# A change to a kernel

A Trainium2 kernel in raw Bass. Each change is traced through the code before it is run; then its result is given, and at the end why.

## The inputs

From the reference program:

~~~python
D_MODEL = 2048
BATCH = 1
SEQ = 256
DEPTH = 1
A_HEADS = 16
A_KV_HEADS = 4
A_HEAD_DIM = 64
A_GROUP = A_HEADS // A_KV_HEADS
WINDOW = 128
A_BLOCK = 128
A_Q_WIDTH = A_HEADS * A_HEAD_DIM
A_KV_WIDTH = A_KV_HEADS * A_HEAD_DIM
N_BUCKETS = 32
MAX_DISTANCE = 128
B_HEADS = 4
B_KEY_DIM = 128
B_VAL_DIM = 256
B_QK_WIDTH = B_HEADS * B_KEY_DIM
B_V_WIDTH = B_HEADS * B_VAL_DIM
B_GATE_RANK = 16
B_GATE_TAU = 16.0
B_CHUNK = 64
D_FF = -(-(8 * D_MODEL) // (3 * 256)) * 256
EPS = 1e-6
NEG_INF = -1e30
IN_SPLITS = (A_Q_WIDTH, A_KV_WIDTH, A_KV_WIDTH,
             B_QK_WIDTH, B_QK_WIDTH, B_V_WIDTH, B_GATE_RANK, B_V_WIDTH,
             D_MODEL, D_MODEL)
IN_WIDTH = sum(IN_SPLITS)
CHUNK = 64
Q_BLOCK = 128
CONV_WIDTH = 1024
CONV_K = 3
MLA_HEADS = 16
Q_LORA = 512
KV_LORA = 512
QK_NOPE = 128
QK_ROPE = 64
V_HEAD = 128
MLA_WIDTH = MLA_HEADS * V_HEAD
ROPE_THETA = 10000.0
MEM_TOKENS = 256
MEM_HEADS = 4
MEM_HEAD_DIM = 256
MEM_WIDTH = MEM_HEADS * MEM_HEAD_DIM
def setup_inputs(seed=0):
    out = dict(first_inputs(seed))
    for name, value in second_inputs(seed + 1).items():
        if name != "x":
            out[name + "_2"] = value
    return out
def setup_inputs(seed=0):
    import zlib
    import numpy as np
    out = dict(_drawn_inputs(seed))
    spreads = {}
    factors = {'norm_mix_g': 3.198,
     'sinks': 20.586,
     'b_gate': 3.283,
     'gla_norm_g': 7.158,
     'norm_ffn_g': 3.615,
     'norm_g_2': 4.453,
     'mla_q_norm_g_2': 39.067,
     'mla_kv_norm_g_2': 45.684,
     'mla_qn_nope_g_2': 40.134,
     'mla_qn_rope_g_2': 56.894,
     'mla_kn_nope_g_2': 42.416,
     'mla_kn_rope_g_2': 60.505,
     'mem_norm_g_2': 36.856,
     'mem_qn_g_2': 38.818,
     'mem_kn_g_2': 44.351}
    for name, (base, spread) in spreads.items():
        noise = np.random.default_rng([zlib.crc32(name.encode()), seed]).standard_normal(out[name].shape)
        drawn = base * np.exp(spread * noise) if base else spread * noise
        out[name] = __import__('jax').numpy.asarray(drawn.astype(out[name].dtype))
    for name, factor in factors.items():
        out[name] = (out[name] * factor).astype(out[name].dtype)
    return out
~~~

## The kernel

This version passes the check below. Parts that the changes do not touch are left out, as marked.

~~~python
from contextlib import ExitStack, contextmanager
import numpy as np
import concourse.bass as bass
from concourse import mybir
ALU = mybir.AluOpType
ACT = mybir.ActivationFunctionType
AX = mybir.AxisListType
F32 = mybir.dt.float32
F32R = mybir.dt.float32r
I32 = mybir.dt.int32
P = 128
S = 256
T = S // P
D = 2048
KT = D // P
CW = 512
# ... lines 17 to 55 left out
GRAN = 1024
RAW, SPL = 8, 4
BIASW = 384
BCOPY = 16
def shape_constants():
# ... lines 61 to 71 left out
    at, cols, o = {}, [], 0
    for name, a in parts.items():
        a = np.asarray(a, np.float32)
        at[name] = (o, a.shape[1])
        o += a.shape[1]
        cols.append(a)
    return at, np.ascontiguousarray(np.concatenate(cols, 1))
# ... lines 79 to 89 left out
class Count:
    def __init__(self):
        self.n, self.i, self.stride = 0, None, 0
    def at(self, k=0):
        v = self.n + k
        return v if self.i is None else v + self.i * self.stride
    def next(self, by=1):
        self.n += by
        return self.at()
    def rounds(self, size, k=0):
        v = (self.n + k) // size
        return v if self.i is None else v + self.i * (self.stride // size)
    def slot(self, size, k=0):
        assert self.stride % size == 0
        return (self.n + k) % size
# ... lines 105 to 108 left out
        for c, by in counts.items():
            c.i, c.stride = i, by
        yield i
        for c, by in counts.items():
            assert c.n - starts[c] == by, (c.n - starts[c], by)
    for c, by in counts.items():
        c.i, c.stride, c.n = None, 0, starts[c] + n * by
def need(eng, sem, value):
    if isinstance(value, int) and value <= 0:
        return
    eng.wait_ge(sem, value)
class Chunk:
    def __init__(self, name, x, x0, kts, per, w, weight, col, step=0):
        self.name, self.x, self.x0, self.kts, self.per, self.w = name, x, x0, kts, per, w
        self.stacked = name in STACKED
        self.weight, self.col, self.step = weight, col, step
        self.grans = kts // per
STACKED = ("glow", "kr")
def segments():
    def one(name, x, x0, kts, weight, col, w=CW, per=2):
        return (name, 1, [Chunk(name, x, x0, kts, per, w, weight, col)])
# ... lines 130 to 132 left out
    out += [one("qa", "A", 0, KT, "w_in", C1["qa"]), one("qa", "A", 0, KT, "w_in", C1["qa"] + CW)]
    out += [one("kva", "A", 0, KT, "w_in", C1["ka"])]
    out += [one("qb", "A", 0, KT, "w_in", C1["qb"]), one("kb", "A", 0, KT, "w_in", C1["kb"])]
    out += [one("vb", "A", 0, KT, "w_in", C1["vb"] + k * CW) for k in range(2)]
    out += [one("ob", "A", 0, KT, "w_in", C1["ob"] + k * CW) for k in range(2)]
    out += [one("glow", "A", 0, KT, "w_in", C1["glow"], w=RANK, per=16)]
    for ks in ((0, 1, 2), (3,)):
        out += [one("gate_a", "A", 0, KT, "w_in", C1["ga"] + k * CW) for k in ks]
        out += [one("proj_a", "B", 0, 8, "w_proj_a", k * CW) for k in ks]
    out += [pairs("gate_b", "A", 0, KT, "w_in", C1["gb"]), *(one("proj_b", "B", 8, 8, "w_proj_b", k * CW) for k in range(4))]
    out += [one("w_out", "A", 0, KT, "w_out", k * CW) for k in range(4)]
    out += [("ffn_up", FF // CW, [Chunk("ffn_gate", "B", 0, KT, 2, CW, "w_ffn_gate", 0, CW),
                                  Chunk("ffn_up", "B", 0, KT, 2, CW, "w_ffn_up", 0, CW)])]
    out += [one("mem_k", "A", 0, KT, "w_mem_kv_2", k * CW) for k in range(2)]
    out += [one("mem_v", "A", 0, KT, "w_mem_kv_2", EH * ED + k * CW) for k in range(2)]
    out += [("ffn_down", 2, [Chunk("ffn_down", "B", 0, FT, 1, GRAN, "w_ffn_down", 0, GRAN)])]
    for h in range(2):
        out += [one("ez", "A", 0, KT, "w_in_2", C2["ez"] + h * CW), one("eq", "A", 0, KT, "w_in_2", C2["eq"] + h * CW)]
        out += [one("ge", "A", 0, KT, "w_in_2", C2["ge"] + k * CW) for k in (2 * h, 2 * h + 1)]
    out += [pairs("mem_out", "B", 8, 8, "w_mem_out_2", 0)]
    out += [one("cq", "A", 0, KT, "w_in_2", C2["cq"])]
    out += [one("kr", "A", 0, KT, "w_in_2", C2["kr"], w=DR, per=8)]
    out += [one("ckv", "A", 0, KT, "w_in_2", C2["ckv"])]
    for h in range(2):
        for n in ("cg", "u", "bg", "cz"):
            out += [one(n, "A", 0, KT, "w_in_2", C2[n] + h * CW)]
    mla = []
    for k in range(4):
        mla += [Chunk("uq", "B", 8, 4, 2, 384, "w_uq_2", k * 384, 4 * 384), Chunk("ukv", "B", 12, 4, 2, CW, "w_ukv_2", k * CW, 4 * CW)]
        j = k // 2
        if k % 2 == 0:
            mla += [Chunk("mz", "A", 0, KT, 2, CW, "w_in_2", C2["mz"] + j * CW, 2 * CW)]
        else:
            mla += [Chunk("gc", "A", 0, KT, 2, CW, "w_in_2", C2["gc"] + j * CW, 2 * CW),
                    Chunk("conv_out", "B", 0, 8, 2, CW, "w_conv_out_2", j * CW, 2 * CW)]
    out += [("mla", 2, mla)]
    out += [one("gm", "A", 0, KT, "w_in_2", C2["gm"] + k * CW) for k in range(4)]
    out += [one("mla_out", "B", 0, KT, "w_mla_out_2", k * CW) for k in range(4)]
    out += [one("w_o", "A", 0, KT, "w_o_2", k * CW) for k in range(4)]
    return out
FIRST = ("ob", "gate_a", "gate_b")
GATED = {"ob": "silu", "gate_a": "sigmoid", "ge": "sigmoid", "mz": "silu", "gc": "sigmoid", "gm": "sigmoid"}
# ... lines 175 to 181 stand in the diff
    SEG = segments()
    ALL = [(c, k) for _, n, cs in SEG for k in range(n) for c in cs]
    with ExitStack() as ctx:
        def sb(name, shape, dt=F32):
            return ctx.enter_context(nc.sbuf_tensor(name, shape, dt))
        def sem(name):
            return ctx.enter_context(nc.semaphore(name))
        raw = sb("raw", [P, RAW, GRAN])
        w_hi = sb("w_hi", [P, SPL, GRAN], F32R)
        w_lo = sb("w_lo", [P, SPL, GRAN], F32R)
        w_hi32 = w_hi[:].bitcast(F32)
        XH = {n: sb(f"x_hi_{n}", [P, KT, S], F32R) for n in "AB"}
        XL = {n: sb(f"x_lo_{n}", [P, KT, S], F32R) for n in "AB"}
        xres = sb("xres", [P, T, D])
# ... lines 196 to 250 left out
        silz = area(32, 16).rearrange("p (k t n) -> p k t n", k=4, t=T)
# ... lines 252 to 280 left out
        def cols(x, k):
            return x[:, k] if len(x.shape) == 4 else x[:, :, k * CW:(k + 1) * CW]
        acc = [ctx.enter_context(nc.psum_tensor(f"acc{i}", [P, T, 512], F32)) for i in range(2)]
        bankt = ctx.enter_context(nc.psum_tensor("banks", [P, 4, 512], F32))
        landed = [sem(f"landed{i}") for i in range(RAW)]
        hi_done, lo_done = sem("hi_done"), sem("lo_done")
        w_used = sem("w_used")
        acc_free = [sem("acc_free0"), sem("acc_free1")]
        unit_src, unit_done, unit_free = sem("unit_src"), sem("unit_done"), sem("unit_free")
# ... lines 290 to 295 stand in the diff
        b_in, b_row, b_ready = sem("b_in"), sem("b_row"), sem("b_ready")
        gla_in, mem_in, fin_in = sem("gla_in"), sem("mem_in"), sem("fin_in")
        squares_done = sem("squares_done")
        x_split, ff_split, part_done = sem("x_split"), sem("ff_split"), sem("part_done")
        scored = sem("scored")
        stored = sem("stored")
        out_ready = sem("out_ready")
        block = ctx.enter_context(nc.Block())
        def weight_src(c, g, i):
            w = ap[c.weight]
            col = c.col if c.step == 0 else c.col + i * c.step
            v = w.rearrange("(k p) n -> p k n", p=P)[:, g * c.per:(g + 1) * c.per, :]
            return v[:, :, bass.ds(col, c.w)]
        @block.sync
        def _(sp):
            def x_quarter(k):
                sp.dma_start(cols(xres, k), cols(ap["x"].rearrange("(t p) n -> p t n", p=P), k)).then_inc(x_in[k], 16)
            def constants():
                sp.dma_start(cst[:, P:], ap["const"][:, P:]).then_inc(c_in, 16)
                o = 0
                for nm, rows in GAINS[1:]:
                    sp.dma_start(grow[o:o + rows, :], ap[nm].rearrange("(r p) -> r p", p=P)).then_inc(g_in, 16)
                    o += rows
                sp.dma_start(onehot, ap["onehot"]).then_inc(b_in, 16)
                sp.dma_start(rel_b, ap["rel_bias"]).then_inc(b_in, 16)
                sp.dma_start(bmask, ap["bias_mask"]).then_inc(b_in, 16)
                sp.dma_start(sinks[:], ap["sinks"].rearrange("(a n) -> a n", a=1).to_broadcast([P, AH])).then_inc(small_in, 16)
                sp.dma_start(rope_g[:, 0, :], ap["mla_qn_rope_g_2"].rearrange("(a n) -> a n", a=1).to_broadcast([P, DR])).then_inc(small_in, 16)
# ... lines 324 to 330 stand in the diff
                    need(sp, lo_done, G.at(1 - RAW))
                    s = G.slot(RAW)
# ... lines 333 to 338 stand in the diff
                        constants()
                def body(i):
                    for c in chunks:
                        for g in range(c.grans):
                            granule(c.per * c.w, weight_src(c, g, i), c.per)
                if n <= 2:
                    for i in range(n):
                        body(i)
                else:
                    with engine_loop(sp, n, {G: sum(c.grans for c in chunks)}) as i:
                        body(i)
                if name == "kva":
                    sp.wait_ge(b_ready, 16)
                    for q in range(0, P, BCOPY):
                        shifted = bass.AP(scratch.tensor, P - 1 - q, [[BIASW, BCOPY], [P * (BIASW + 1), AH], [1, 2 * P]])
                        sp.dma_start(bias_t[q:q + BCOPY], shifted).then_inc(b_ready, 16)
            for k in range(3):
                sp.wait_ge(out_ready, k + 1)
                sp.dma_start(out.rearrange("(t p) n -> p t n", p=P)[:, :, k * CW:(k + 1) * CW],
                             xres[:, :, k * CW:(k + 1) * CW]).then_inc(stored, 16)
            for t in range(T):
                sp.wait_ge(out_ready, 4 + t)
                sp.dma_start(out[t * P:(t + 1) * P, 3 * CW:], xres[:, t, 3 * CW:]).then_inc(stored, 16)
            sp.wait_ge(stored, 16 * 5)
        @block.tensor
        def _(pe):
            G, C, U, XS = Count(), Count(), Count(), Count()
            mm = pe.matmul
            def granule(c, g, bank, first_k=0, last_k=None):
                pe.wait_ge(lo_done, G.at(1))
                s = G.slot(SPL)
                per, w = c.per, c.w
                hi = w_hi[:, s, 0:per * w].rearrange("p (k n) -> p k n", k=per)
                lo = w_lo[:, s, 0:per * w].rearrange("p (k n) -> p k n", k=per)
                for k in range(per):
                    kt = g * per + k
                    for t in range(T):
                        xh = XH[c.x][:, c.x0 + kt, t * P:(t + 1) * P]
                        xl = XL[c.x][:, c.x0 + kt, t * P:(t + 1) * P]
                        o = acc[bank][:, t, 0:w]
                        mm(o, xh, hi[:, k, :], start=(kt == first_k), stop=False)
                        mm(o, xh, lo[:, k, :], start=False, stop=False)
                        last = mm(o, xl, hi[:, k, :], start=False, stop=(kt == (last_k or c.kts) - 1))
                last.then_inc(w_used, 1)
                G.n += 1
            def stacked(c):
                w = c.w
                o = acc[C.slot(2)][:, 0, 0:S]
                for g in range(c.grans):
                    pe.wait_ge(lo_done, G.at(1))
                    both = w_hi[:, G.slot(SPL), 0:2 * c.per * w].rearrange("p (k n) -> p k n", k=c.per)
                    for k in range(c.per):
                        kt = g * c.per + k
                        mm(o[0:2 * w], both[:, k, :], XH["A"][:, kt, :], start=(kt == 0), stop=False, skip_group_check=True)
                        last = mm(o[0:w], both[:, k, 0:w], XL["A"][:, kt, :], start=False, stop=(kt == KT - 1), skip_group_check=True)
                    last.then_inc(w_used, 1)
                    G.n += 1
# ... lines 396 to 418 left out
            def back(k):
                for c, g in behind[0:k]:
                    if g == 0:
                        need(pe, acc_free[C.slot(2)], C.rounds(2))
                        if c.name in late:
                            late.remove(c.name)
                            activations()
                    if c.stacked:
                        stacked(c)
                    else:
                        granule(c, g, C.slot(2))
                    if g == c.grans - 1:
                        C.next()
                del behind[0:k]
# ... lines 433 to 435 left out
            def unit(fill, taken=False):
                pe.wait_ge(unit_src, U.at(1))
                if taken:
                    pe.wait_ge(unit_free, U.at())
                need(pe, unit_free, U.at(-3))
                u = U.slot(4)
                last = fill(bankt[:, u, :], stage[:, u, :])
                last.then_inc(unit_done, 1)
                U.n += 1
# ... lines 445 to 457 left out
            def turn_from(v, c0):
                def fill(b, s):
                    for k in range(2):
                        for t in range(T):
                            last = tr(b[:, (2 * k + t) * P:(2 * k + t + 1) * P], v[:, t, c0 + k * P:c0 + (k + 1) * P])
                    return last
                return fill
            def turn_quarter(v):
                unit(turn_from(v, 0))
                unit(turn_from(v, 256))
            def with_turn(c, v, waits=()):
                need(pe, acc_free[C.slot(2)], C.rounds(2))
                for g in range(c.grans):
                    if g in waits:
                        activations()
                    if g == 2:
                        turn_quarter(v)
                    granule(c, g, C.slot(2))
                C.n += 1
            def product_and_turn(name, total, into):
                one(name)
                for k in range(3):
                    with_turn(next_one(name), cols(total, k))
                with_turn(next_one(into), cols(total, 3), (0, 2, 4, 6))
            def turn_x(k):
                pe.wait_ge(x_in[k], 16)
                turn_quarter(cols(xres, k))
# ... lines 485 to 491 stand in the diff
            for g in range(c.grans):
                activations()
                granule(c, g, C.slot(2))
                if g in (0, 2, 4):
                    turn_x(g // 2 + 1)
            C.n += 1
            pe.wait_ge(c_in, 16)
# ... lines 499 to 565 left out
            for h in range(BH):
# ... lines 567 to 571 left out
                def products(ns, h=h):
                    def fill(bk, s):
                        for j, n in enumerate(ns):
# ... lines 575 to 601 left out
            for k in range(3):
                with_turn(next_one("w_out"), cols(xres, k))
            with_turn(chunks[0], cols(xres, 3), (0, 2, 4, 6))
            chunk(chunks[1])
            def ffn_pair(mem=None):
# ... lines 607 to 609 left out
                if mem is None:
                    chunk(chunks[1])
                else:
                    with_turn(chunks[1], cols(memx, mem))
# ... lines 614 to 632 left out
            def down_step(o, k, s, quarters, first, last):
                for t in range(T):
                    xh, xl = XH["B"][:, k, t * P:(t + 1) * P], XL["B"][:, k, t * P:(t + 1) * P]
                    for q in quarters:
                        hi, lo = w_hi[:, s, q * CW:(q + 1) * CW], w_lo[:, s, q * CW:(q + 1) * CW]
                        mm(o[q][t], xh, hi, start=first, stop=False)
                        mm(o[q][t], xh, lo, start=False, stop=False)
                        ins = mm(o[q][t], xl, hi, start=False, stop=last)
                return ins
            def down_pass(o, part):
                for j in range(FG):
                    FS.n += 1
                    pe.wait_ge(ff_split, FS.n)
                    if part and j in (2, 3):
                        turn_quarter(cols(xres, j - 2))
                    b = 4 * ((part * FG + j) % 2)
                    end = j == FG - 1
                    for k in range(2 if part and end else 4):
                        pe.wait_ge(lo_done, G.at(1))
                        down_step(o, b + k, G.slot(SPL), (0, 1), j == 0 and k == 0, end and k == 3).then_inc(w_used, 1)
                        G.n += 1
                if part:
                    pe.wait_ge(lo_done, G.at(2))
                    down_step(o, b + 2, G.slot(SPL), (0,), False, False)
                    down_step(o, b + 3, G.slot(SPL, 1), (0,), False, True).then_inc(part_done, 1)
                    for k in (2, 3):
                        down_step(o, b + k, G.slot(SPL), (1,), False, k == 3).then_inc(w_used, 1)
                        G.n += 1
# ... lines 661 to 664 left out
            down_pass([[acc[C.slot(2, q)][:, t, :] for t in range(T)] for q in range(2)], 1)
            C.n += 2
            def first_mem_gate(c):
                need(pe, acc_free[C.slot(2)], C.rounds(2))
                for g in range(c.grans):
                    if g in (0, 2, 4, 6):
                        activations()
                    if g in (2, 3):
                        turn_quarter(cols(xres, g))
                    granule(c, g, C.slot(2))
                C.n += 1
            for h2 in range(2):
# ... lines 677 to 688 left out
                for hh, h in enumerate(heads):
# ... lines 690 to 700 left out
                for hh, h in enumerate(heads):
# ... lines 702 to 723 left out
            def with_pair(name, at, more=None, v=None):
                c = find(name)
                need(pe, acc_free[C.slot(2)], C.rounds(2))
                for g in range(c.grans):
                    if g == at:
                        if v is None:
                            unit(turn_pair)
                            unit(turn_pair)
                        else:
                            turn_quarter(v)
# ... lines 734 to 752 left out
            for h in range(2):
# ... lines 754 to 756 left out
                turn_quarter(cgt)
# ... lines 758 to 760 left out
            def mla_pair(ks, uq, ukv, *others, turn=False):
                chunk(uq)
                chunk(ukv)
                if turn:
                    turn_quarter(side2)
# ... lines 766 to 783 left out
                for h, t, o in both:
                    rows = slice(h * DR, (h + 1) * DR)
# ... lines 786 to 802 left out
                            for k in range(t + 1):
                                last = mm(o, work[:, 1024 + h * 384 + (t + k) * P:1024 + h * 384 + (t + k + 1) * P],
                                          kvv[:, k, h * DV:(h + 1) * DV], start=(k == 0), stop=(k == t))
                    return last
                unit(fill, taken=True)
            for k in range(4):
                o = 7 * (k % 2)
                mla_pair(MLA_BACK[0], *chunks[o:o + 3])
# ... lines 811 to 819 stand in the diff
            for _ in range(2):
                one("w_o")
            c = next_one("w_o")
            first = c.grans - 2
            need(pe, acc_free[C.slot(2)], C.rounds(2))
            for g in range(first):
                granule(c, g, C.slot(2))
            pe.wait_ge(lo_done, G.at(2))
            for t in range(T):
                for g in range(2):
                    hi, lo = (w[:, G.slot(SPL, g), :].rearrange("p (k n) -> p k n", k=c.per) for w in (w_hi, w_lo))
                    for k in range(c.per):
                        kt = (first + g) * c.per + k
                        xh, xl = XH[c.x][:, kt, t * P:(t + 1) * P], XL[c.x][:, kt, t * P:(t + 1) * P]
                        o = acc[C.slot(2)][:, t, :]
                        mm(o, xh, hi[:, k, :], start=False, stop=False)
                        mm(o, xh, lo[:, k, :], start=False, stop=False)
                        last = mm(o, xl, hi[:, k, :], start=False, stop=(kt == KT - 1))
                last.then_inc(part_done, 1)
        class Walk:
            def __init__(self, eng):
                self.eng = eng
                self.G, self.E, self.C, self.U, self.R = Count(), Count(), Count(), Count(), Count()
                self.next, self.part = 0, 0
            def split_next(self, most=SPL):
# ... lines 845 to 874 left out
            def back(self, k):
                n = min(SPL - self.lead, self.most)
                if len(self.finished) > 1 or (self.finished and self.behind and self.behind[0].grans < SPL):
                    while self.finished:
                        self.take(self.finished.pop(0))
                self.ahead(n)
                while self.finished:
                    self.take(self.finished.pop(0))
                self.most -= n
                self.lead += n - k
                assert self.lead >= 0
                for _ in range(k):
                    self.left -= 1
                    if self.left == 0:
                        self.finished.append(self.behind.pop(0))
                        self.left = self.behind[0].grans if self.behind else 0
            def back_end(self):
# ... lines 892 to 894 left out
                if self.most:
                    while (self.next, self.part) != (self.after, self.head(self.after - 1, SPL)):
# ... lines 897 to 899 left out
            def slot(self, k=0):
                return stage[:, self.U.slot(4, k), :]
        @block.scalar
        def _(act):
# ... lines 904 to 909 left out
            def split(c):
                s, r, n = W.G.slot(SPL), W.G.slot(RAW), c.per * c.w
                act.wait_ge(landed[r], (W.G.rounds(RAW) + 1) * 16)
                need(act, w_used, W.G.at(1 - SPL))
                if c.stacked:
                    hi = w_hi[:, s, 0:2 * n].rearrange("p (k d n) -> p k d n", d=2, n=c.w)[:, :, 0, :]
                    ins = act.activation(hi, raw[:, r, 0:n].rearrange("p (k n) -> p k n", n=c.w), ACT.Copy)
                else:
                    ins = act.activation(w_hi[:, s, 0:n], raw[:, r, 0:n], ACT.Copy)
                ins.then_inc(hi_done, 1)
                W.G.n += 1
            W.split = split
            def split_unit(dst, kt, gain=None):
                act.wait_ge(unit_done, W.U.at(1))
                b = W.bank()
                act.wait_ge(act_req, W.R.at(1))
                if gain is None:
                    ins = act.activation(XH[dst][:, kt:kt + 2, :].rearrange("p k s -> p (k s)"), b, ACT.Copy)
                else:
                    for k in range(2):
                        ins = act.activation(XH[dst][:, kt + k, :], b[:, k * S:(k + 1) * S], ACT.Copy,
                                             scale=gcol[:, gain + k:gain + k + 1])
                ins.then_inc(act_done, 1)
                W.R.next()
                W.U.n += 1
            def norm_split(dst, kt0, kts, gain):
                for p in range(kts // 2):
                    split_unit(dst, kt0 + 2 * p, gain + 2 * p)
            def product_and_turn(dst, gain=None):
                for k in range(4):
                    plain()
                    W.some(1)
                    for p in range(2):
                        split_unit(dst, 4 * k + 2 * p, None if gain is None else gain + 4 * k + 2 * p)
# ... lines 944 to 948 left out
            def half_tanh(dst, c):
                a = acc[W.C.slot(2)]
                half = r_half if c.name == "ffn_gate" else r_two_half if c.name in SECOND else r_one_half
                assert half is not r_one_half or c.name in FIRST
# ... lines 953 to 968 left out
            def gated(*into):
                for dst in into or (None,):
                    W.split_next()
                    if dst is None:
# ... lines 973 to 991 left out
            places = [cols(merged1, k) for k in range(3)]
# ... lines 993 to 995 left out
            for k, ahead in enumerate((2, 2, 2, 1)):
                for kt in (4 * k, 4 * k + 2):
                    split_unit("A", kt, GCOL["norm_mix_g"] + kt)
                W.ahead(ahead)
            def x_squares(ks):
                for k in ks:
                    for t in range(T):
# ... lines 1003 to 1008 stand in the diff
            skip_units(1)
            act.wait_ge(b_row, 1)
            copies = bass.AP(scratch.tensor, 0, [[P * (BIASW + 1), AH], [BIASW + 1, BCOPY], [1, BIASW]])
            act.dma_start(copies, bias_row.unsqueeze(1).to_broadcast([AH, BCOPY, BIASW])).then_inc(b_ready, 16)
            skip_units(1)
            plain()
            skip_units(4)
# ... lines 1016 to 1021 left out
            for g in range(AKV):
                for b in range(T):
# ... lines 1024 to 1042 left out
                    act.activation(XH["B"][:, 2 * g:2 * g + 2, b * P:(b + 1) * P],
# ... lines 1044 to 1076 left out
            for h in range(BH):
# ... lines 1078 to 1085 left out
                split_unit("B", 8 + 2 * h)
            W.back_end()
            gated(cols(merged1, 3))
            plain()
            gated(*(cols(side1, k) for k in range(4)))
            product_and_turn("A")
            act.dma_start(memx, ap["mem_2"].rearrange("(t p) n -> p t n", p=P)).then_inc(mem_in, 16)
            product_and_turn("B", GCOL["norm_ffn_g"])
            def ffn_pass(units=2, mem=None):
# ... lines 1095 to 1097 left out
                if mem is not None:
                    for kt in (4 * mem, 4 * mem + 2):
                        split_unit("A", kt, GCOL["mem_norm_g_2"] + kt)
# ... lines 1101 to 1116 left out
            def hidden_split(j):
# ... lines 1118 to 1121 left out
                for k in range(4):
                    ins = act.activation(XH["B"][:, b + k, :], ffT[:, o + k, :], ACT.Copy)
# ... lines 1124 to 1133 left out
            for j in range(FG + 1, 2 * FG):
                hidden_split(j)
                W.ahead(4)
                if j in (FG + 2, FG + 3):
                    for kt in (4 * (j - FG - 2), 4 * (j - FG - 2) + 2):
                        split_unit("A", kt, GCOL["norm_final_g"] + kt)
# ... lines 1140 to 1143 left out
            for k in (2, 3):
                for kt in (4 * k, 4 * k + 2):
                    split_unit("A", kt, GCOL["norm_final_g"] + kt)
                for t in range(T):
                    ins = act.activation(squared[:, k - 2, t, :], xres[:, t, k * CW:(k + 1) * CW], ACT.Square,
# ... lines 1149 to 1151 left out
            places += [cols(merged2, k) for k in range(4)]
            for h2 in range(2):
                gated()
                W.split_next(SPL - 1)
                act.wait_ge(w_used, W.E.at(this().grans))
                act.activation(eq_squares, acc[W.C.slot(2)][:], ACT.Square).then_inc(squares_done, 1)
# ... lines 1158 to 1169 left out
                for hh in range(2):
                    act.wait_ge(act_req, W.R.at(1))
                    for t in range(T):
                        o, k = slice(t * 256, (t + 1) * 256), 2 * hh + t
# ... lines 1174 to 1181 left out
                for hh in range(2):
                    split_unit("B", 8 + 4 * h2 + 2 * hh)
                W.back_end()
            plain(4)
            def conv_split(h):
                for p in range(2):
                    act.wait_ge(act_req, W.R.at(1))
                    kt = 4 * h + 2 * p
                    act.activation(XH["B"][:, kt:kt + 2, :].rearrange("p k s -> p (k s)"), cvT[h][:, p * 512:(p + 1) * 512],
# ... lines 1191 to 1196 left out
            for p in range(2):
                split_unit("B", 8 + 2 * p, GCOL["mla_q_norm_g_2"] + 2 * p)
            plain()
            W.more()
            for p in range(2):
                split_unit("B", 12 + 2 * p, GCOL["mla_kv_norm_g_2"] + 2 * p)
# ... lines 1203 to 1227 left out
            def mla_pair(i, pr):
# ... lines 1229 to 1231 left out
                a = acc[W.C.slot(2)]
# ... lines 1233 to 1241 left out
                kv4 = acc[W.C.slot(2)][:].rearrange("p t (h n) -> p t h n", h=2)
# ... lines 1243 to 1261 left out
                    evac_unit(work[:, 1024 + h * 384:1024 + (h + 1) * 384], 384)
                W.ahead(4)
                W.back_end()
                skip_units(1)
            for i in range(2):
                for pr in range(4):
                    mla_pair(i, pr)
# ... lines 1269 to 1277 stand in the diff
            plain(4)
        @block.vector
        def _(dve):
            W = Walk(dve)
            V = Count()
            XS = Count()
            SRC, REQ, SQ = Count(), Count(), Count()
            def split(c):
                s, r, n = W.G.slot(SPL), W.G.slot(RAW), c.per * c.w
                dve.wait_ge(hi_done, W.G.at(1))
                if c.stacked:
                    both = "p (k d n) -> p k d n"
                    ins = dve.tensor_tensor(w_hi[:, s, 0:2 * n].rearrange(both, d=2, n=c.w)[:, :, 1, :],
                                            raw[:, r, 0:n].rearrange("p (k n) -> p k n", n=c.w),
                                            w_hi32[:, s, 0:2 * n].rearrange(both, d=2, n=c.w)[:, :, 0, :], ALU.subtract)
                else:
                    ins = dve.tensor_tensor(w_lo[:, s, 0:n], raw[:, r, 0:n], w_hi32[:, s, 0:n], ALU.subtract)
                ins.then_inc(lo_done, 1)
                W.G.n += 1
# ... lines 1297 to 1301 left out
            TT, TS, STT, CP = dve.tensor_tensor, dve.tensor_scalar, dve.scalar_tensor_tensor, dve.tensor_copy
# ... lines 1303 to 1305 left out
            def rsqrt(n, dim):
# ... lines 1307 to 1311 left out
                for _ in range(3):
                    TT(q, y, y, ALU.mult).then_inc(step, 1)
                    dve.wait_ge(step, V.next())
                    STT(q, q, -0.5, ms, ALU.mult, ALU.mult).then_inc(step, 1)
                    dve.wait_ge(step, V.next())
                    STT(y, q, 1.5, y, ALU.add, ALU.mult).then_inc(step, 1)
# ... lines 1318 to 1344 left out
            def turn_and_split(dst, kt0, kts, gain, fill, back=()):
                n, lag = kts // 2, 2
                for p in range(n + lag):
# ... lines 1348 to 1353 left out
                    if p >= lag:
                        low_part(dst, kt0 + 2 * (p - lag), None if gain is None else gain + 2 * (p - lag), asked=not back)
# ... lines 1356 to 1358 left out
            def low_part(dst, kt, gain=None, asked=False):
                if not asked:
                    ask_high()
                dve.wait_ge(unit_done, W.U.at(1))
                b = W.bank()
                dve.wait_ge(act_done, W.R.next())
                hi, lo = XH[dst], XL[dst]
                if gain is None:
                    TT(lo[:, kt:kt + 2, :].rearrange("p k s -> p (k s)"), b,
                            hi[:, kt:kt + 2, :].rearrange("p k s -> p (k s)").bitcast(F32), ALU.subtract).then_inc(unit_free, 1)
                    dve.wait_ge(unit_free, W.U.next())
                else:
                    for k in range(2):
                        ins = STT(lo[:, kt + k, :], b[:, k * S:(k + 1) * S], gcol[:, gain + k:gain + k + 1],
                                  hi[:, kt + k, :].bitcast(F32), ALU.mult, ALU.subtract)
                    ins.then_inc(unit_free, 1)
                    dve.wait_ge(unit_free, W.U.next())
# ... lines 1376 to 1385 left out
            def turned_quarter(dst, k, gain=None, meanwhile=None):
# ... lines 1387 to 1393 left out
                for p in range(2):
                    kt = 4 * k + 2 * p
                    low_part(dst, kt, None if gain is None else gain + kt, asked=True)
                activations()
            def product_and_turn(dst, total, side):
                for k in range(4):
                    take_add_times(cols(total, k), cols(side, k))
# ... lines 1401 to 1403 left out
            def ask_tanh(c):
                dve.wait_ge(w_used, W.E.next(c.grans))
                a = acc[W.C.slot(2)]
# ... lines 1407 to 1411 left out
            def take_scaled(dst, by):
                W.split_next()
                dve.wait_ge(w_used, W.E.next(this().grans))
                a = acc[W.C.slot(2)]
# ... lines 1416 to 1429 left out
            def take_silu(dst, c=None):
                if c is None:
# ... lines 1432 to 1435 left out
                STT(dst, etmp[:], 1.0, a[:], ALU.add, ALU.mult).then_inc(acc_free[W.C.slot(2, -1)], 1)
                dve.wait_ge(acc_free[W.C.slot(2, -1)], W.C.rounds(2, 1))
            def take_times(dst):
                W.split_next()
                dve.wait_ge(w_used, W.E.next(this().grans))
                a = acc[W.C.slot(2)]
                W.C.next()
                wait_gate()
                STT(dst, dst, 1.0, a[:], ALU.add, ALU.mult).then_inc(acc_free[W.C.slot(2, -1)], 1)
                dve.wait_ge(acc_free[W.C.slot(2, -1)], W.C.rounds(2, 1))
            def take_add_times(dst, side):
                W.split_next()
                dve.wait_ge(w_used, W.E.next(this().grans))
                a = acc[W.C.slot(2)]
                W.C.next()
                wait_gate()
                STT(side, side, 1.0, a[:], ALU.add, ALU.mult).then_inc(acc_free[W.C.slot(2, -1)], 1)
# ... lines 1453 to 1455 left out
            def take_add(dst):
                W.split_next()
                dve.wait_ge(w_used, W.E.next(this().grans))
                a = acc[W.C.slot(2)]
                W.C.next()
                STT(dst, a[:], 0.5, dst, ALU.mult, ALU.add).then_inc(acc_free[W.C.slot(2, -1)], 1)
                dve.wait_ge(acc_free[W.C.slot(2, -1)], W.C.rounds(2, 1))
            def take(c):
# ... lines 1464 to 1468 left out
                a = acc[W.C.slot(2)]
                W.C.next()
                if c.name in GATED:
# ... lines 1472 to 1474 left out
                    STT(into, etmp[:], 1.0, a[:], ALU.add, ALU.mult).then_inc(acc_free[W.C.slot(2, -1)], 1)
                elif c.name == "conv_out":
                    side, total = into
                    wait_gate()
                    STT(side, side, 1.0, a[:], ALU.add, ALU.mult).then_inc(acc_free[W.C.slot(2, -1)], 1)
# ... lines 1480 to 1483 left out
                elif c.name in TIMES:
                    wait_gate()
                    STT(into, into, 1.0, a[:], ALU.add, ALU.mult).then_inc(acc_free[W.C.slot(2, -1)], 1)
# ... lines 1487 to 1494 left out
            dve.sem_inc(unit_src, 1 + KT // 2)
            SRC.n += 1 + KT // 2
# ... lines 1497 to 1500 left out
            dve.sem_inc(act_req, KT // 2)
            REQ.n += KT // 2
            W.next, W.part = 1, 0
            W.ahead(1)
            for k, ahead in enumerate((2, 2, 2, 1)):
                for kt in (4 * k, 4 * k + 2):
                    low_part("A", kt, GCOL["norm_mix_g"] + kt, asked=True)
# ... lines 1508 to 1511 left out
            def other_gains():
# ... lines 1513 to 1515 left out
                two = gcol[:, GCOL["norm_final_g"]:GCOL["norm_final_g"] + KT]
                TT(two, two, gcol[:, GCOL["norm_g_2"]:GCOL["norm_g_2"] + KT], ALU.mult).then_inc(step, 1)
                dve.wait_ge(step, V.next())
            def take_queries():
                dve.wait_ge(w_used, W.E.next(this().grans))
                a = acc[W.C.slot(2)]
# ... lines 1522 to 1564 left out
            a = acc[W.C.slot(2)]
# ... lines 1566 to 1652 left out
            for t in range(T):
                dve.wait_ge(unit_done, W.U.at(1))
                z = etmp[:, t, :]
                STT(z, W.bank(), r_one[:, t:t + 1], b_gate, ALU.mult, ALU.add).then_inc(unit_free, 1)
# ... lines 1657 to 1659 left out
                STT(gtmp[:, t, :], loga[:, t, :], -2.0, z, ALU.mult, ALU.add).then_inc(step, 1)
# ... lines 1661 to 1670 left out
            for t in range(T):
# ... lines 1672 to 1679 left out
                STT(qb[:, t, :], qb[:, t, :], float(BK) ** -0.5, gtmp[:, 0, :], ALU.mult, ALU.mult).then_inc(unit_free, 1)
# ... lines 1681 to 1713 left out
            for h in range(BH):
# ... lines 1715 to 1728 left out
                STT(state[:, 1, :], state[:, 0, :], dec[:, h * 4 + 1:h * 4 + 2], odd[:, 0:BV], ALU.mult, ALU.add).then_inc(step, 1)
                dve.wait_ge(step, V.next())
                STT(state[:, 2, :], state[:, 1, :], dec[:, h * 4 + 2:h * 4 + 3], even[:, BV:2 * BV], ALU.mult, ALU.add).then_inc(unit_free, 2)
# ... lines 1732 to 1817 left out
            for k, (shift, add) in enumerate(((0.0, 0.0), (0.25, TWO_PI / 4))):
# ... lines 1819 to 1822 left out
                STT(tmp, turns, -c1, ang, ALU.mult, ALU.add).then_inc(step, 1)
                dve.wait_ge(step, V.next())
                STT(tmp, turns, -c2, tmp, ALU.mult, ALU.add).then_inc(step, 1)
                dve.wait_ge(step, V.next())
                STT(tmp, turns, -c3, tmp, ALU.mult, ALU.add).then_inc(step, 1)
# ... lines 1828 to 1883 left out
            def hidden_split(j, meanwhile=None):
                if j >= 2:
                    dve.wait_ge(w_used, W.G.at(-4))
# ... lines 1887 to 1933 left out
            def add_part(k):
                a = acc[W.C.slot(2)]
                W.C.next()
                TT(cols(xres, k), a[:], cols(xres, k), ALU.add).then_inc(acc_free[W.C.slot(2, -1)], 1)
# ... lines 1938 to 1942 left out
            dve.wait_ge(part_done, 1)
# ... lines 1944 to 1984 left out
            for h2 in range(2):
# ... lines 1986 to 1990 left out
                W.split_next(SPL - 1)
                W.E.next(this().grans)
                a = acc[W.C.slot(2)]
# ... lines 1994 to 2046 left out
                for hh in range(2):
                    dve.wait_ge(unit_done, W.U.at(1))
                    ns = stage[:, W.U.slot(4, 2), :].rearrange("p (t n) -> p t n", t=T)
                    for t in range(T):
                        k = 24 + 2 * hh + t
                        ins = STT(ns[:, t, :], W.bank()[:, t * 256:(t + 1) * 256], sm[:, k:k + 1], ezs[:, t, hh * ED:(hh + 1) * ED],
# ... lines 2053 to 2058 left out
                for hh in range(2):
                    low_part("B", 8 + 4 * h2 + 2 * hh)
                W.back_end()
            activations()
            for k in range(4):
                take_times(cols(merged2, k))
                for t in range(T):
                    v = xres[:, t, k * CW:(k + 1) * CW]
                    ins = STT(v, v, r_final[:, t:t + 1], fin_g[:, k * CW:(k + 1) * CW], ALU.mult, ALU.mult)
            ins.then_inc(step, 1)
            dve.wait_ge(step, V.next())
            def conv_split(h):
                for p in range(2):
# ... lines 2072 to 2077 left out
                    TT(XL["B"][:, kt:kt + 2, :].rearrange("p k s -> p (k s)"), y,
                       XH["B"][:, kt:kt + 2, :].rearrange("p k s -> p (k s)").bitcast(F32), ALU.subtract).then_inc(unit_free, 1)
# ... lines 2080 to 2085 left out
            def conv_half(h):
# ... lines 2087 to 2092 left out
                a = acc[W.C.slot(2)]
# ... lines 2094 to 2103 left out
                for j in range(CONVK):
                    for kt in range(4):
# ... lines 2106 to 2109 left out
                        else:
                            ins = STT(y, v, gcol[:, g:g + 1], y, ALU.mult, ALU.add)
# ... lines 2112 to 2120 left out
                STT(etmp[:], etmp[:], 1.0, a[:], ALU.add, ALU.mult).then_inc(acc_free[W.C.slot(2, -1)], 1)
# ... lines 2122 to 2157 left out
            a = acc[W.C.slot(2)]
# ... lines 2159 to 2170 left out
            for p in range(2):
                low_part("B", 8 + 2 * p, GCOL["mla_q_norm_g_2"] + 2 * p)
# ... lines 2173 to 2177 left out
            for t in range(T):
                STT(kr[:, t, :], kr[:, t, :], sm[:, 2 + t:3 + t], rope_g[:, 1, :], ALU.mult, ALU.mult).then_inc(step, 1)
# ... lines 2180 to 2186 left out
            W.ahead(SPL - 1)
            dve.wait_ge(w_used, W.E.next(latent_key.grans))
            a = acc[W.C.slot(2)]
# ... lines 2190 to 2196 left out
            for p in range(2):
                low_part("B", 12 + 2 * p, GCOL["mla_kv_norm_g_2"] + 2 * p)
# ... lines 2199 to 2209 left out
            def mla_pair(i, pr, uq, ukv, *others):
# ... lines 2211 to 2229 left out
                gate, total = cols(silz, j), cols(merged2, j)
# ... lines 2231 to 2237 left out
                for u, (x, n, o) in enumerate(((q4[:, :, :, 0:DN], DN, 12), (kx, DN, 20), (rotated, DR, 16))):
# ... lines 2239 to 2246 left out
                for h in range(2):
                    dve.wait_ge(unit_done, W.U.at(1))
                    o = h * 384
                    STT(work[:, o:o + 384], W.bank()[:, 0:384], MLA_SCALE, mask3.rearrange("p k n -> p (k n)"), ALU.mult, ALU.add).then_inc(unit_free, 1)
# ... lines 2251 to 2266 left out
                for t in range(T):
                    for h in range(2):
                        o = (pr % 2) * 256 + h * DV
                        z = silz[:, j, t, o:o + DV]
                        ins = STT(z, b[:, t * 256 + h * DV:t * 256 + (h + 1) * DV], sm[:, 24 + 2 * h + t:25 + 2 * h + t], z, ALU.mult, ALU.mult)
                ins.then_inc(unit_free, 1)
                dve.wait_ge(unit_free, W.U.next())
            for i in range(2):
                for k in range(2):
                    mla_pair(i, 2 * k, *mla_cc[7 * k:7 * k + 3])
                    mla_pair(i, 2 * k + 1, *mla_cc[7 * k + 3:7 * k + 7])
            W.background(3)
            for p in range(KT // 2):
# ... lines 2280 to 2288 stand in the diff
            product_and_turn("A", merged2, side3)
            for k in range(3):
                take_add(cols(xres, k))
                tell(out_ready)
            W.split_next()
            a = acc[W.C.slot(2)]
            for t in range(T):
                dve.wait_ge(part_done, 2 + t)
                v = xres[:, t, 3 * CW:]
                STT(v, a[:, t, :], 0.5, v, ALU.mult, ALU.add).then_inc(out_ready, 1)
_FLAT = ("norm_mix_g", "sinks", "b_gate", "gla_norm_g", "norm_ffn_g", "norm_final_g", "norm_g_2", "conv_w_2",
         "mla_q_norm_g_2", "mla_kv_norm_g_2", "mla_qn_nope_g_2", "mla_qn_rope_g_2", "mla_kn_nope_g_2", "mla_kn_rope_g_2",
         "mem_norm_g_2", "mem_qn_g_2", "mem_kn_g_2", "positions_2")
def kernel(**inputs):
    import concourse.bacc as _bacc
    from concourse.bass_utils import run_bass_kernel_spmd as _run
    nc = _bacc.Bacc("TRN2", target_bir_lowering=False, num_devices=1, dynamic_dma_scratch_size=1024)
    arrays, ap = {}, {}
    given = {n: np.ascontiguousarray(a) for n, a in inputs.items()}
    for n, a in given.items():
        given[n] = a.reshape(-1) if n in _FLAT else a if a.ndim == 2 and n == "rel_bias" else a.reshape(a.shape[-2:])
# ... lines 2310 to 2318 left out
~~~

## The check

Each version is built for the chip and then run in the instruction-level simulator with its race detector on. The run must end, and the outputs must be finite and agree with the reference within bounds. A version can fail by a data race, a semaphore race, a deadlock, NaN or inf, wrong values, a read of memory that it has not written, or a refusal by the build. The simulator fills memory that was never written with NaN and refuses most reads of bytes that still belong to an earlier tile.

## Change 1, to the kernel above

~~~diff
--- before.py
+++ after.py
@@ -175,7 +175,7 @@
 TIMES = ("proj_a",)
 SECOND = ("ez", "ge", "cz", "mz", "gc", "gm")
 FG = FT // 4
-GM_FIRST, GM_BACK = 3, (3, 3, 3, 3, 3, 2, 2, 2)
+GM_FIRST, GM_BACK = 3, ((3, 3), (3, 3), (3, 2), (2, 2))
 MLA_BACK = ((3, 2, 2, 1), (4, 3, 3, 2))
 SWA_BACK = [(3, 2, 1)] * (AKV * T - 1) + [(3, 1, 2)]
 def build(nc, ap, out, scratch):
@@ -290,6 +290,7 @@
         act_req, act_done = sem("act_req"), sem("act_done")
         step = sem("step")
         astep = sem("astep")
+        x_first = [sem(f"x_first{k}") for k in range(2)]
         x_in = [sem(f"x_in{k}") for k in range(4)]
         c_in, g_in, small_in = sem("c_in"), sem("g_in"), sem("small_in")
         ident_in, first_gain_in = sem("ident_in"), sem("first_gain_in")
@@ -324,7 +325,10 @@
                 sp.dma_start(rope_g[:, 1, :], ap["mla_kn_rope_g_2"].rearrange("(a n) -> a n", a=1).to_broadcast([P, DR])).then_inc(small_in, 16)
                 for t in range(T):
                     sp.dma_start(posi[:, t:t + 1], ap["positions_2"].rearrange("(t p a) -> t p a", p=P, a=1)[t]).then_inc(small_in, 16)
-            x_quarter(0)
+            def x_eighth(k):
+                o = slice(k * CW // 2, (k + 1) * CW // 2)
+                sp.dma_start(xres[:, :, o], ap["x"].rearrange("(t p) n -> p t n", p=P)[:, :, o]).then_inc(x_first[k], 16)
+            x_eighth(0)
             G = Count()
             for name, n, chunks in SEG:
                 def granule(dst_size, src, shape):
@@ -333,6 +337,8 @@
                     dst = raw[:, s, 0:dst_size].rearrange("p (k n) -> p k n", k=shape)
                     sp.dma_start(dst, src).then_inc(landed[s], 16)
                     G.n += 1
+                    if G.i is None and G.n == 1:
+                        x_eighth(1)
                     if G.i is None and G.n in (2, 4, 6):
                         x_quarter(G.n // 2)
                     if G.i is None and G.n == RAW:
@@ -485,7 +491,9 @@
             pe.wait_ge(ident_in, 16)
             pe.wait_ge(first_gain_in, 16)
             unit(lambda b, s: tr(b[:, 0:GAINS[0][1]], grow_first))
-            turn_x(0)
+            for p in range(2):
+                pe.wait_ge(x_first[p], 16)
+                unit(turn_from(cols(xres, 0), p * 256))
             c = next_one("qa")
             for _ in range(16):
                 tr(acc[1][:, 0, 0:P], ident)
@@ -811,9 +819,10 @@
                 mla_pair(MLA_BACK[1], *chunks[o + 3:o + 7], turn=(k == 0))
             background("gm", "gm", "gm")
             back(GM_FIRST)
-            for p in range(KT // 2):
-                unit(turn_from(cols(silz, p // 2), (p % 2) * 256))
-                back(GM_BACK[p])
+            for j in range(KT // 4):
+                turn_quarter(cols(silz, j))
+                for k in GM_BACK[j]:
+                    back(k)
             one("gm")
             activations()
             product_and_turn("mla_out", merged2, "w_o")
@@ -1003,6 +1012,8 @@
                         ins = act.activation(x_squared[:, k, t, :], xres[:, t, k * CW:(k + 1) * CW], ACT.Square,
                                              accum_out=sm[:, 4 + 4 * t + k:5 + 4 * t + k])
                 return ins
+            for k in range(2):
+                act.wait_ge(x_first[k], 16)
             x_squares((0, 1))
             plain()
             x_squares((2, 3)).then_inc(squares_done, 1)
@@ -1269,9 +1280,11 @@
             W.background(3)
             places += [cols(side3, k) for k in range(3)]
             W.back(GM_FIRST)
-            for p in range(KT // 2):
-                W.back(GM_BACK[p])
-                split_unit("B", 2 * p)
+            for j in range(KT // 4):
+                for k in GM_BACK[j]:
+                    W.back(k)
+                for p in range(2):
+                    split_unit("B", 4 * j + 2 * p)
             W.back_end()
             gated(cols(side3, 3))
             product_and_turn("A")
@@ -2280,9 +2293,11 @@
                 dve.sem_inc(unit_src, 1)
                 SRC.n += 1
             W.back(GM_FIRST)
-            for p in range(KT // 2):
-                W.back(GM_BACK[p])
-                low_part("B", 2 * p)
+            for j in range(KT // 4):
+                for k in GM_BACK[j]:
+                    W.back(k)
+                for p in range(2):
+                    low_part("B", 4 * j + 2 * p)
             activations()
             W.back_end()
             take_sigmoid()
~~~

### Trace

1. Hunks in order.
 - `GM_BACK` goes from eight integers to four pairs.
 - Two new semaphores, `x_first[0..1]`.
 - On `sp`, `x_quarter(0)` becomes `x_eighth(0)`, with `x_eighth(1)` issued once `G.n == 1`. They write `xres` columns 0:256 and 256:512.
 - On `pe`, `turn_x(0)` becomes two waits on `x_first`, each followed by a unit.
 - On `pe`, the gm loop becomes one `turn_quarter` and two `back` calls per trip.
 - On `act`, two waits on `x_first` come before `x_squares((0, 1))`.
 - The `act` and `dve` gm loops become back, back, split, split. The three gm loops touch `silz`, `XH["B"]`, `XL["B"]`, `bankt`, `w_used`, `unit_free` and `act_req`.

2. x load bytes. `o = slice(k * CW // 2, (k + 1) * CW // 2)` gives 0:256 for k=0 and 256:512 for k=1. Source and destination are both [128, 2, 256] fp32. The union is exactly the old `cols(xres, 0)`. Quarters 1..3 still come at `G.n` 2, 4 and 6. Every column of `xres` is therefore loaded once.

3. Is `x_eighth(1)` issued exactly once, and early enough? `G.n` only rises, and the first chunk `qa` is not looped. Thus `G.n == 1` holds once, right after granule 0. Before it, `need(sp, lo_done, G.at(1 - RAW))` has value -7 and emits no wait. `sp` cannot be blocked by PE there, so PE waiting on `x_first[1]` cannot form a cycle.

4. Semaphores. Each `x_first[k]` receives one DMA of +16 and is waited at 16. The Trainium skill's DMA page says only the full 16 means that all data landed, and warns about two DMAs in flight on one semaphore; here each DMA has its own. Nothing clears them, and two engines waiting is harmless. The printed semaphores are below the 256 on the core, of which some are reserved, with two more.

5. Does PE read the half it waited for? `unit(turn_from(cols(xres, 0), p * 256))` reads `v[:, t, c0 + k*P : ...]`. For p=0 that is columns 0..255, for p=1 columns 256..511, matching `x_first[p]`. The unit count is still 1 + 8, and `dve.sem_inc(unit_src, 1 + KT // 2)` gives 9. Consumers run `split_unit`/`low_part` at kt 0, 2, 4, ... in unit order, so kt pairs still match.

6. Removed wait: `x_in[0]`. The printed waits on `x_in` are in `turn_x`, now called with g//2+1 = 1, 2, 3 only. No printed line waits on `x_in[0]`. Omitted lines could, but nothing shown indicates it. `x_in[0]` is merely allocated and idle.

7. ACT reads of `xres` in `x_squares`. Eight `split_unit` calls come first, each with `act.wait_ge(unit_done, W.U.at(1))`. Those PE units follow PE's waits for all the x loads, so quarters 0 and 1 are already ordered. The new `x_first` waits add a direct edge for quarter 0, and both increments arrive regardless of ACT, so they cannot hang.

8. gm counts. The old sequence after 3 is 3,3,3,3,3,2,2,2. The new one flattens to (3,3),(3,3),(3,2),(2,2), which is the same. Sum 21 + 3 = 24 = three chunks of 8 granules. PE, ACT and DVE all use the flattened order, so `behind`, `lead` and `finished` evolve as before. All printed users of `GM_BACK` are converted.

9. Do the indices agree? PE: `turn_quarter(cols(silz, j))` makes units 2j (columns 0:256) and 2j+1 (256:512), as p//2 and p%2 did. ACT and DVE use kt = 4j + 2p: j=0 gives 0, 2; j=1 gives 4, 6; j=3 gives 12, 14. These are the same eight pairs of `XH["B"]`/`XL["B"]`.

10. Can the batching of two units deadlock? Number units from 0 in the gm phase.
 - j=0: PE does units 0, 1, which need only earlier `mla` units freed, then granules 3..5 and 6..8 (FIRST took 0..2).
 - DVE/ACT: with lead 4 at the start, the first `W.back(3)` splits none (lead 1), the next two split 3 each, up to index 9. Index 9 needs `w_used` of 6 in this phase; PE has used 0..5 with no help from units 0 or 1 being freed. PE's granule 8 needs index 8 split, and index 8 needs only 5 used. Then units 0, 1 are freed.
 - j=1: units 2, 3 use the remaining ring banks. Granules 9..14 follow.
 - j=2: unit 4 needs unit 0 free and unit 5 needs unit 1 free; both were freed at the end of DVE's j=0, which needed nothing past PE's j=0.
 - j=3: units 6, 7 need units 2, 3. DVE frees those after its fifth back, which splits to index 15 and needs 12 used. PE reaches 12 in the first back of j=1.
 No cycle appears.

11. Accumulator ring. PE's granule 16 starts chunk 2 in the first back of j=2 and needs chunk 0 evacuated. Chunk 0 ends in the third back (total 9), so the fourth back takes it. DVE's fourth back follows `low_part` of units 0, 1 and asks only for splits to index 12, hence 9 used, which PE reached in j=0. Chunk 1 ends in the sixth back and is taken in the seventh; PE reaches 18 without it. This closes.

12. Request order between DVE and ACT. `low_part("B", ...)` has `asked` false, so `ask_high()` comes before its `dve.wait_ge(unit_done, ...)`. ACT waits `act_req` then increments `act_done`. Both engines interleave takes and splits identically, so the `R` counts pair up. The body of `ask_high` is left out.

13. PSUM. Unit U writes `bankt[:, U%4]`; its previous holder U-4 is covered by `need(pe, unit_free, U.at(-3))`, and DVE increments `unit_free` after waiting `act_done`. Units 2j and 2j+1 lie in different banks, and `acc` holds the other four.

14. Could a gm take overwrite `silz` before PE turns it, if `side3` shares that area? The area of `side3` is left out. Column 0 is written at the fourth back, after units 0, 1; column 1 at the seventh, after units 2, 3. A column-for-column overlay would hold. An offset overlay cannot be judged from printed lines and is not assumed.

15. Weighing. No fault was found on any printed path. The riskiest new access is PE's reuse of unit banks 4..7 while consumers run two backs before freeing; `need(pe, unit_free, U.at(-3))` orders it, and step 10 shows the frees arrive. The residual risk is an unseen waiter on `x_in[0]` or an unseen overlay. The forecast is that the version passes.

Verdict before the run: it passes the check (chance of passing: 90 in 100).

### Result

The version passed the check. It also gave the right result on a Trainium2 chip.

## Why change 1 passed

A near version failed with a semaphore race:

~~~text
SemaphoreRace: PE (I-1585) waits for semaphore $120 x_in0 >= 16, which can be met by SP (I-52) (incremented it to 16) and also by SP (I-54) (incremented it to 32): on hardware the wait may pass after either.
~~~

From that version to this one (the hunks that bear on the fault; 4 others are left out):

~~~diff
--- before.py
+++ after.py
@@ -292,4 +291,5 @@
         step = sem("step")
         astep = sem("astep")
+        x_first = [sem(f"x_first{k}") for k in range(2)]
         x_in = [sem(f"x_in{k}") for k in range(4)]
         c_in, g_in, small_in = sem("c_in"), sem("g_in"), sem("small_in")
@@ -328,5 +328,5 @@
             def x_eighth(k):
                 o = slice(k * CW // 2, (k + 1) * CW // 2)
-                sp.dma_start(xres[:, :, o], ap["x"].rearrange("(t p) n -> p t n", p=P)[:, :, o]).then_inc(x_in[0], 16)
+                sp.dma_start(xres[:, :, o], ap["x"].rearrange("(t p) n -> p t n", p=P)[:, :, o]).then_inc(x_first[k], 16)
             x_eighth(0)
             G = Count()
@@ -494,5 +493,5 @@
             unit(lambda b, s: tr(b[:, 0:GAINS[0][1]], grow_first))
             for p in range(2):
-                pe.wait_ge(x_in[0], 16 * (p + 1))
+                pe.wait_ge(x_first[p], 16)
                 unit(turn_from(cols(xres, 0), p * 256))
             c = next_one("qa")
@@ -1014,5 +1013,6 @@
                                              accum_out=sm[:, 4 + 4 * t + k:5 + 4 * t + k])
                 return ins
-            act.wait_ge(x_in[0], 16 * 2)
+            for k in range(2):
+                act.wait_ge(x_first[k], 16)
             x_squares((0, 1))
             plain()
~~~

The riskiest place is the split of the first x load into two DMAs that PE awaits one after the other. This version gives each its own semaphore: `x_first = [sem(f"x_first{k}") for k in range(2)]`. `x_eighth(k)` ends in `.then_inc(x_first[k], 16)` and PE runs `pe.wait_ge(x_first[p], 16)`, so only the DMA of columns 256p to 256p+255 can meet that wait.

The near version put both on `x_in[0]` and waited for `16 * (p + 1)`. The message names `x_in0 >= 16`, which SP's I-52 (to 16) or I-54 (to 32) can meet. The Trainium skill's DMA page gives the rule: a DMA's engines finish independently, completion is not FIFO per issuing engine, and two DMAs in flight on one semaphore can fill each other's count. A wait for 16 could therefore pass with part of columns 0:256 still missing. ACT's wait for 32 needed both full counts and is not the one named.

The regrouped gm loop holds because all three engines flatten `GM_BACK` to 3,3,3,3,3,2,2,2 and `need(pe, unit_free, U.at(-3))` still guards each bank. The message names nothing in this loop.

The trace in hindsight. Step 4 decided it: "here each DMA has its own", with the skill's shared-semaphore warning. Step 10's count holds: `W.back(GM_FIRST)` and the first trip take 3, 3, 3, so from the starting lead of 4, whose setting is not printed, the splits reach index 9 before units 0 and 1 are freed, and index 9 needs 9 - 3 = 6 uses, granules 0..5. Step 15's "unit banks 4..7" is loose wording: `bankt` has four slots, `U.slot(4)`, 0 to 3, which units 4 to 7 take again. Steps 6, 12 and 14 lean on left-out lines (`x_in[0]` waiters, `ask_high`, `side3`); the pass settles these doubts for the simulator, and the right result on the chip agrees.

To carry over. When one DMA is split into two that a consumer awaits one at a time, check that each part has its own semaphore rather than rising thresholds on a shared one, unless the later part's increment is ordered after the wait for the earlier part or after the earlier part's full count.
